# A change to a kernel

A Trainium2 kernel in raw Bass. Each change is traced through the code before it is run; then its result is given, and at the end why.

## The inputs

From the reference program:

~~~python
D_MODEL = 1024
BATCH = 1
SEQ = 512
DEPTH = 2
N_A_LAYERS = DEPTH // 2
N_B_LAYERS = DEPTH - N_A_LAYERS
D_FF = ((8 * D_MODEL // 3 + 255) // 256) * 256
N_FFN_PER_LAYER = 2
POOL_WINDOWS = (2, 4, 8, 16)
POOL_GROUPS = len(POOL_WINDOWS)
POOL_GROUP_DIM = D_MODEL // POOL_GROUPS
ATTN_GROUPS = ((128, 1), (512, 4), (2048, 16))
N_ATTN_GROUPS = len(ATTN_GROUPS)
HEAD_DIM = 64
HEADS_PER_GROUP = D_MODEL // (2 * HEAD_DIM)
QKV_WIDTH = N_ATTN_GROUPS * HEADS_PER_GROUP * HEAD_DIM
O_WIDTH = HEADS_PER_GROUP * HEAD_DIM
ROPE_THETA = 10000.0
N_NORMS_PER_LAYER = 6
RMS_EPS = 1e-6
NEG_BIG = -1e30
CTX_LEN = 256
GRID_W = 64
N_MIXERS = 4
GROUP_W = D_MODEL // N_MIXERS
D_MIX = GROUP_W * N_MIXERS
HG_DK = 64
HG_DV = 64
HG_HEADS = GROUP_W // HG_DV
HG_CHUNK = 64
GA_HEADS = GROUP_W // HEAD_DIM
GA_KV = GA_HEADS // 2
DF_V = 64
DF_QK = DF_V // 2
DF_HEADS = GROUP_W // DF_V
WN_HEADS = GROUP_W // HEAD_DIM
WN_KV = WN_HEADS // 2
WINDOW = 128
Q_BLOCK = 128
LN_EPS = 1e-5
def setup_inputs(seed=0):
    out = dict(first_inputs(seed))
    for name, value in second_inputs(seed + 1).items():
        if name != "x":
            out[name + "_2"] = value
    return out
def setup_inputs(seed=0):
    import zlib
    import numpy as np
    out = dict(_drawn_inputs(seed))
    spreads = {}
    factors = {'ctx_2': 8.0,
     'c_ctx_2': 4.564,
     'b_ada_2': 7.286,
     'hg_lb_logits_2': 8.0,
     'hg_norm_g_2': 8.0,
     'ga_q_norm_g_2': 8.0,
     'ga_k_norm_g_2': 8.0,
     'df_lambda_2': 8.0,
     'df_subln_g_2': 8.0,
     'wn_sink_2': 8.0}
    for name, (base, spread) in spreads.items():
        noise = np.random.default_rng([zlib.crc32(name.encode()), seed]).standard_normal(out[name].shape)
        drawn = base * np.exp(spread * noise) if base else spread * noise
        out[name] = __import__('jax').numpy.asarray(drawn.astype(out[name].dtype))
    for name, factor in factors.items():
        out[name] = (out[name] * factor).astype(out[name].dtype)
    return out
~~~

## The kernel

This version passes the check below. Parts that the changes do not touch are left out, as marked.

~~~python
import math
from contextlib import ExitStack, nullcontext
import numpy as np
import concourse.bass as bass
from concourse import mybir
from concourse.alu_op_type import AluOpType as ALU
F32 = mybir.dt.float32
F32R = mybir.dt.float32r
BF16 = mybir.dt.bfloat16
I32 = mybir.dt.int32
ACT = mybir.ActivationFunctionType
AX = mybir.AxisListType
P = 128
D = 1024
KC = D // P
SEQ, CTX = 512, 256
TOK = SEQ + CTX
HALF = TOK // 2
D_FF = 2816
FC = D_FF // P
FF_PARTS = (8, 8, 6)
DEPTH = 2
EPS, LN_EPS = 1e-6, 1e-5
NEG = -1e30
HEAD = 64
A_WIN = (128, 128, 128)
A_DIL = (1, 4, 16)
A_HEADS = 8
GRID_W = 64
POOL_WINDOWS = (2, 4, 8, 16)
PAD = 16
LEVELS = 7
ALPHA = (2.0 * DEPTH) ** 0.25
NQ = TOK // P
LQ = SEQ // P
TILE = KC * P
RAW, SPLIT = 4, 2
FOUR = 4 * P
GROUPS = DEPTH * 3 * D // FOUR
ADA_FFNS = ((0, 1), (1, 0), (1, 1))
PAR_WIDTHS = {
# ... lines 42 to 49 left out
NPAR = _at
CON_WIDTHS = {"ident": P, "ones": P, "blk": P, "rot32": P, "rot16": P, "rot8": P, "invf": 1, "cnt": 4 * PAD,
# ... lines 52 to 56 left out
NCON = CON_AT["cos16"]
NTAB = _at - NCON
MASKS = ("ident", "g0diag", "g0prev", "g1diag", "g1off", "g2diag", "g2off", "wprev", "wnext", "blk32")
NMASK = len(MASKS) * P
NLOW = LEVELS - 1
BLK = 32
NLEV = 2 * NLOW * BLK
# ... lines 64 to 120 left out
    def pool():
        plan.extend(("cols", "pool_w_in", (0,), m * P) for m in range(KC))
        plan.extend(("group", g) for g in (0, 2))
        plan.extend(("cols", "pool_w_out", (0,), m * P) for m in range(KC))
    def attention():
        for hp in range(A_HEADS // 2):
            for g in range(3):
                plan.append(("cols", "attn_w_q", (0,), (g * 4 + hp) * P))
                plan.append(("cols", "w_k", (), (g * 4 + hp) * P))
                plan.append(("cols", "w_v", (), (g * 4 + hp) * P))
        plan.extend(("attn_o", m) for m in range(0, KC, 2))
# ... lines 132 to 158 left out
IS_ADA = [t[0] == "ada" for t in tile_plan()]
NT = len(IS_ADA)
LOADED = [n for n, ada in enumerate(IS_ADA) if not ada]
NS = len(LOADED)
# ... lines 163 to 175 left out
def turns(engine, times):
    return engine.Fori(0, times) if times > 1 else nullcontext(0)
# ... lines 178 to 189 left out
        elif t[0] == "mix_o":
            w = a["w_out_2"][t[1]][:, t[2] * P:(t[2] + 1) * P].reshape(4, 4, HEAD, P)
            w = np.stack([w[0], w[1][[0, 2, 1, 3]], w[2], w[3][[0, 2, 1, 3]]])
        elif t[0] == "group":
            w = a["pool_w_group"][0, t[1]:t[1] + 2].reshape(2, 2, P, 2, P).transpose(0, 3, 1, 2, 4)
        else:
            w = a["attn_w_o"][0][:, t[1] * P:(t[1] + 2) * P].reshape(4, P, 2, P).transpose(2, 0, 1, 3)
        w = w.reshape(-1, P, P)
        out[n, :, :len(w)] = w.transpose(1, 0, 2)
    return out.reshape(NT * P, TILE)
def lay_out_parameters(a):
    fm = lambda v: v.reshape(-1, P).T
    both = lambda v: np.concatenate([v, v], 1).T
    every = lambda v: np.broadcast_to(v.reshape(1, -1), (P, v.size))
    cc = np.stack([a["c_2"][0], a["c_ctx_2"]]).reshape(2, KC, P).transpose(2, 1, 0).reshape(P, -1)
    parts = {
        "norm": fm(a["norm_gain"]), "kv": fm(a["kv_norm_gain"]), "pscale": fm(a["pool_scale"]),
        "bada": fm(a["b_ada_2"]), "lng": fm(a["ln_g_2"]), "lnb": fm(a["ln_b_2"]), "cc": cc,
        "lb": fm(a["hg_lb_logits_2"]), "hgn": both(a["hg_norm_g_2"]), "gaq": both(a["ga_q_norm_g_2"]),
        "gak": both(a["ga_k_norm_g_2"]), "dfg": both(a["df_subln_g_2"]), "sink": every(a["wn_sink_2"]),
        "dfl": every(a["df_lambda_2"]),
    }
    return np.concatenate([parts[n] for n in PAR_WIDTHS], 1)
def dilated_units():
    units = []
    for i in range(LQ):
        for h in range(2):
            blocks = [(0, j, "g0diag" if j == i else "g0prev") for j in range(max(i - 1, 0), i + 1)]
            for g in (1, 2):
                blocks += [(g, j, f"g{g}diag" if j == i else f"g{g}off") for j in range(i + 1)]
            units.append((i, h, blocks))
    return units
def all_keys(i):
    return [(0, j, None) for j in (range(NQ) if i < LQ else range(LQ, NQ))]
def window_keys(i):
    near = [(0, j, {-1: "wprev", 0: None, 1: "wnext"}[j - i]) for j in range(i - 1, i + 2) if 0 <= j < LQ]
    return (near if i < LQ else []) + [(0, j, None) for j in range(LQ, NQ)]
class Tally:
    def __init__(self):
        self.n = {}
    def take(self, name, k=1):
        at = self.n.get(name, 0)
        self.n[name] = at + k
        return at
    def at(self, name):
        return self.n.get(name, 0)
WORK = 9664
CONST_LOADS = 4 + KC
MAGIC = 1.5 * 2.0 ** 23
C1, C2, C3 = 6.28125, 0.0019350051879882812, 3.0199159819567529e-07
PI_IN = 3.1415925
def build(nc, wts, par, con, tab, masks, levels, pos, x, ctx_in, out, scratch, stop=None):
    ctx = ExitStack()
    with ctx:
        def sb(name, shape, dt=F32):
            return ctx.enter_context(nc.sbuf_tensor(name, shape, dt))
        def sem(name):
            return ctx.enter_context(nc.semaphore(name))
        raw = sb("raw", [P, RAW, TILE])
        wh = sb("wh", [P, SPLIT, TILE], F32R)
        wl = sb("wl", [P, SPLIT, TILE], F32R)
        xh = sb("xh", [P, KC, TOK], F32R)
        xl = sb("xl", [P, KC, TOK], F32R)
        ah = sb("ah", [P, KC * TOK], F32R)
        al = sb("al", [P, KC * TOK], F32R)
        hc = sb("hc", [P, KC, TOK])
        tb = sb("tb", [P, NTAB])
        mk = sb("mk", [P, NMASK], BF16)
        lev = sb("lev", [P, 2, NLOW, BLK], BF16)
        pr = sb("pr", [P, NPAR])
        cn = sb("cn", [P, NCON])
        ada = sb("ada", [P, DEPTH, 24, 2])
        sm = sb("sm", [P, 128])
        work = sb("work", [P, WORK])
        ps = ctx.enter_context(nc.psum_tensor("ps", [P, 8, 512], F32))
        ada_all = ada[:, :, :, :].rearrange("p l m s -> p (l m) s")
        def col(name, i=0, n=1):
            return pr[:, PAR_AT[name] + i:PAR_AT[name] + i + n]
        def const(name, n=None):
            return cn[:, CON_AT[name]:CON_AT[name] + (n or CON_WIDTHS[name])]
        def mask(name):
            return mk[:, MASKS.index(name) * P:(MASKS.index(name) + 1) * P]
        ident, ones = const("ident"), const("ones")
        eps_c, ln_eps_c, one_c, pi2_c = sm[:, 0:1], sm[:, 1:2], sm[:, 2:3], sm[:, 3:4]
        mx, negm, den, rden = sm[:, 4:6], sm[:, 6:8], sm[:, 8:11], sm[:, 11:13]
        esink, lamc, lnlb, ln1lb = sm[:, 13:16], sm[:, 16:18], sm[:, 22:26], sm[:, 26:30]
        hs, sd = sm[:, 32:44], sm[:, 44:56]
        lt = sm[:, 64:96]
        def ahk(k, n=SEQ):
            return ah[:, k * n:(k + 1) * n]
        def alk(k, n=SEQ):
            return al[:, k * n:(k + 1) * n]
        def area(at, n):
            assert at + n <= WORK, (at, n)
            return work[:, at:at + n]
        fo = area(0, KC * SEQ).rearrange("p (k t) -> p k t", k=KC)
# ... lines 286 to 319 left out
        def runs(n):
            return [(0, HALF), (HALF, HALF)] if n == TOK else [(0, n)]
        def in_runs(v, n):
            return v[:, 0:n].rearrange("p (b t) -> p b t", b=len(runs(n)))
        def banks(b, n):
            return ps[:, b:b + len(runs(n)), 0:runs(n)[0][1]]
        def tokens(what, layer):
            return SEQ if layer == DEPTH - 1 and what in "qg" else TOK
        PHASES = [("ffn", 0, 0), ("pool",), ("ffn", 0, 1), ("keep",), ("ffn", 1, 0), ("dilated",), ("ffn", 1, 1)]
# ... lines 329 to 332 left out
        PHASES = PHASES[:stop]
        H_TOTAL = KC * (1 + sum(p[0] in ("ffn", "pool", "dilated", "mix") for p in PHASES))
        q2, sg2, o2 = area(0, TOK), area(TOK, TOK), area(2 * TOK, TOK)
        ta, tbuf = area(3 * TOK, 512), area(3 * TOK + 512, 512)
        sq2 = area(3 * TOK, TOK)
        k2, v2 = area(3 * TOK + 1024, TOK), area(4 * TOK + 1024, TOK)
        P2AT = 5 * TOK + 1024
        fv1, fv2 = area(4608, SEQ), area(P2AT, TOK)
        sq_q, sz, sk, sv, sg, so, sz2 = (area(i * TOK, TOK) for i in range(7))
        se, sw = area(7 * TOK, TOK), area(8 * TOK, TOK)
        SX = 7 * TOK
        levels_of = [area(SX + i * LEVELS * P, LEVELS * P) for i in range(2)]
        SX += 2 * LEVELS * P
        qi = [area(SX + i * P, P) for i in range(3)]
        kd = [area(SX + (3 + i) * P, P) for i in range(2)]
        kdt = [area(SX + (5 + i) * P, P) for i in range(2)]
        state = area(SX + 7 * P, P)
        near = [area(SX + (8 + 2 * i) * P, 2 * P).rearrange("p (h t) -> p h t", h=2) for i in range(2)]
        far = [area(SX + (12 + 2 * i) * P, 2 * P).rearrange("p (h t) -> p h t", h=2) for i in range(2)]
        SX += 16 * P
        lowp = area(SX, 2 * NLOW * BLK).rearrange("p (h l t) -> p h l t", h=2, l=NLOW)
        lows = area(SX + 2 * NLOW * BLK, 2 * BLK).rearrange("p (h t) -> p h t", h=2)
        def level(s, l):
            return levels_of[s % 2][:, l * P:(l + 1) * P]
        def order(way):
            return [LQ, LQ + 1, 0, 1, 2, 3] if way == 0 else [5, 4, 3, 2, 1, 0]
        def has_output(t, layer):
            return t < out_tiles(layer)
        def attention(kind, layer=0):
            units = []
            if kind == "dilated":
                for i, h, blocks in dilated_units():
                    units.append(dict(i=i, part=HEAD * h, width=HEAD, blocks=blocks, h=h, add=False))
            else:
                for i in range(out_tiles(layer)):
                    for h in range(2):
                        keys = window_keys(i) if kind == "window" else all_keys(i)
                        for m in range(2 if kind == "diff" else 1):
                            w = HEAD // 2 if kind == "diff" else HEAD
                            units.append(dict(i=i, part=HEAD * h + w * m, width=w, blocks=keys, h=h, add=m == 1))
            return units
        def out_tiles(layer):
            return NQ if layer < DEPTH - 1 else LQ
        def buffers(kind):
            if kind == "dilated":
                q = lambda u, g: qk1[u["part"]:u["part"] + u["width"], 2 * g, u["i"] * P:(u["i"] + 1) * P]
                k = lambda u, g, j, n: qk1[u["part"]:u["part"] + u["width"], 2 * g + 1, j * P:(j + n) * P]
                v = lambda u, g, j: v1[:, g, j * P + HEAD * u["h"]:j * P + HEAD * (u["h"] + 1)]
                p = [area(4608, 1280)]
                pt = [area(4608 + 1280 * (s + 1), 1280) for s in range(2)]
                o = t1.rearrange("p s t -> p (s t)")[:, 0:SEQ]
            else:
                q = lambda u, g: q2[u["part"]:u["part"] + u["width"], u["i"] * P:(u["i"] + 1) * P]
                k = lambda u, g, j, n: k2[u["part"]:u["part"] + u["width"], j * P:(j + n) * P]
                v = lambda u, g, j: v2[:, j * P + HEAD * u["h"]:j * P + HEAD * (u["h"] + 1)]
                p = [area(P2AT + TOK * s, TOK) for s in range(2)]
                pt = [area(P2AT + TOK * (s + 2), TOK) for s in range(2)]
                o = o2
            return q, k, v, p, pt, o
        def slot(i, unit):
            n = len(unit["blocks"]) * P
            at = 2 * 512 if i % 2 == 0 else 7 * 512 - max(n, 1024)
            return ps[:, :, :].rearrange("p b n -> p (b n)")[:, at:at + n]
        def over(unit):
            return len(unit["blocks"]) > 8
        def o_psum(i, kind):
            return ps[:, 7 if i % 2 or kind == "dilated" else 4, 0:HEAD]
        def groups(unit):
            n = len(unit["blocks"])
            return [range(a, min(a + 4, n)) for a in range(0, n, 4)]
        def pass_tiles(kind, hp):
            if kind == "diff":
                return "qkvg"
            return "kvqg" if hp == 0 else "qg"
        def tiles_of(name, *rest):
            if name == "attend":
                return len(pass_tiles(*rest[1:]))
            if name == "ffn":
                return 2 * FC + len(FF_PARTS) * KC
            return dict(pool=2 * KC + 2, keep=0, dilated=9 * (A_HEADS // 2) + KC // 2, ada=0, scan=5, mix=KC)[name]
        def has_ada(layer, i):
            return (layer, i) in ADA_FFNS
        def halves(v, l):
            n = 1 << l
            v = v.rearrange("p (a c) -> p a c", c=2 * n)
            return v[:, :, 0:n], v[:, :, n:2 * n]
        def far_products(way):
            out_ = []
            for l, s0, q0, n in ((6, 0, 64, 64), (5, 0, 32, 32), (5, 64, 96, 32)):
                if way:
                    s0, q0 = q0, s0
                out_.append((slice(s0, s0 + n), slice(q0, q0 + n), l))
            return out_
        def hs_of(layer):
            return hs[:, 0:2 * out_tiles(layer)]
        def lnsq(k):
            return area(k % 2 * TOK, TOK)
        def x_parts(layer=None):
            n = SEQ if layer is None else TOK
            src = (lambda k: tt[:, k % 2, :]) if layer is None else (lambda k: area(k % 2 * TOK, TOK))
            return [(src(k), xh[:, k, 0:n], xl[:, k, 0:n]) for k in range(KC)]
        def kv_parts():
            return [(tt[:, k % 2, :], ahk(k), alk(k)) for k in range(KC)]
# ... lines 436 to 440 left out
            def load(n, src, slot_, i, per):
                ada = IS_ADA[n - RAW]
                sp.wait_ge(ada_done if ada else lo_done, i * per[ada] + (freed[ada] + 1))
                freed[ada] += 1
                sp.dma_start(raw[:, slot_, :], src).then_inc(raw_in[slot_], 16)
# ... lines 446 to 465 left out
        def _(pool):
            c = Tally()
            def remainder(n):
                pool.wait_ge(hi_done, n + 1)
                pool.tensor_tensor(wl[:, n % SPLIT, :], raw[:, LOADED[n] % RAW, :], wh[:, n % SPLIT, :].bitcast(F32),
                                   ALU.subtract).then_inc(lo_done, 1)
# ... lines 472 to 501 left out
            def low_parts(parts, ready):
                for src, hi, lo in parts:
                    pool.wait_ge(part_hi, c.take("part") + 1)
                    pool.tensor_tensor(lo, src, hi.bitcast(F32), ALU.subtract).then_inc(ready, 1)
            used = 2
            for name, *rest in PHASES:
                if name in ("ffn", "pool", "dilated", "ada"):
                    remainders(used)
                    low_parts(x_parts(rest[0] if name == "ada" else None), x_ready)
                if name == "dilated":
                    low_parts(kv_parts(), a_ready)
                used += tiles_of(name, *rest)
# ... lines 514 to 518 left out
        def _(act):
            c = Tally()
            def own(ins):
                c.take("own")
                ins.then_inc(act_own, 1)
                act.wait_ge(act_own, c.at("own"))
            def give(ins, s, name):
                c.take(name)
                ins.then_inc(s, 1)
            def get(s, name, k=1):
                c.take(name, k)
                act.wait_ge(s, c.at(name))
            def hi(n):
                if n < NS:
                    at = LOADED[n]
                    act.wait_ge(raw_in[at % RAW], 16 * (at // RAW + 1))
                    act.activation(wh[:, n % SPLIT, :], raw[:, at % RAW, :], ACT.Copy).then_inc(hi_done, 1)
            def tile():
                n = c.take("tile")
                act.wait_ge(tile_done, n + 1)
                hi(n + 2)
                return n
            def tiles_loop(k):
                n0 = c.take("tile", k)
                loop_tiles(n0, k // 4, lambda i, n, j: None)
# ... lines 544 to 553 left out
            def exp_ln_tables():
                act.preload_act_table_set("natural_log_exp_and_others")
            def square(src):
                n = c.take("sq")
                if n >= 2:
                    act.wait_ge(sq_used, n - 1)
                act.activation(sq[:, n % 2, :], src, ACT.Square).then_inc(sq_ready, 1)
            def rstd(bank, scale=1.0 / D, bias=None):
                own(act.activation(bank, bank, ACT.Ln, bias=bias if bias is not None else eps_c, scale=scale))
                act.activation(bank, bank, ACT.Exp, scale=-0.5).then_inc(rstd_ready, 1)
            def norm_bank():
                return ps[:, 4 + c.take("norm") % 2, :]
            def norm(sem_, at, src):
                for k in range(KC):
                    act.wait_ge(sem_, at(k))
                    square(src(k))
                act.wait_ge(sq_used, c.at("sq"))
                rstd(norm_bank())
            def high_parts(parts):
                for src, hi, lo in parts:
                    act.wait_ge(part_ready, c.take("part") + 1)
                    act.activation(hi, src, ACT.Copy).then_inc(part_hi, 1)
            def h_squares():
                base = c.at("h")
                norm(h_ready, lambda k: base + k + 1, lambda k: hc[:, k, 0:SEQ])
                high_parts(x_parts())
            def f_squares():
                n = c.at("tile")
                norm(taken, lambda k: n - KC + k + 1 + 4, lambda k: fo[:, k, :])
            def ffn(layer, i):
                h_squares()
                for part in FF_PARTS:
                    def silu(i, n, j):
                        if j % 2 == 0:
                            act.wait_ge(taken, i * 4 + (n + 1))
                            act.activation(sil[:, j // 2, :], ps[:, n % 4, :], ACT.Silu).then_inc(sil_ready, 1)
                    n0 = c.take("tile", 2 * part)
                    loop_tiles(n0, part // 2, silu)
                    if part != FF_PARTS[-1]:
                        tiles_loop(KC)
                exp_ln_tables()
                for m in range(KC):
                    tile()
                    if m:
                        act.wait_ge(taken, c.at("tile") - 1 + 4)
                        square(fo[:, m - 1, :])
                act.wait_ge(taken, c.at("tile") + 4)
                square(fo[:, KC - 1, :])
                act.wait_ge(sq_used, c.at("sq"))
                rstd(norm_bank())
                c.take("h", KC)
            def pool():
                h_squares()
                tiles_loop(KC)
                tile(), tile()
                tiles_loop(KC)
                f_squares()
                c.take("h", KC)
            def keep():
                act.wait_ge(h_ready, c.at("h") + KC)
                act.dma_start(scratch, hc[:, :, 0:SEQ]).then_inc(h0_out, 16)
            def attend(kind, scale, sink=None, layer=0):
                units = attention(kind, layer)
                q, k, v, p, pt, o = buffers(kind)
                lag = 0 if kind == "dilated" else 1
                u0, g0 = c.at("unit"), c.at("group")
                ends = []
                for u in units:
                    ends.append(g0 + len(groups(u)) + (ends[-1] - g0 if ends else 0))
                def evacuate(i):
                    for b, blocks in enumerate(groups(units[i])):
                        c.take("group")
                        if b % 2 == 0:
                            act.wait_ge(pt_full, c.at("group"))
                            if i >= 2:
                                act.wait_ge(o_full, u0 + i - 1)
                            n = len(blocks) * P
                            act.activation(pt[i % 2][:, blocks[0] * P:blocks[0] * P + n],
                                           ps[:, (c.at("group") - 1) % 2, 0:n], ACT.Copy).then_inc(pt_act, 1)
                for i, u in enumerate(units):
                    n = len(u["blocks"]) * P
                    act.wait_ge(neg_ready, u0 + i + 1)
                    if i >= len(p):
                        act.wait_ge(pt_full, ends[i - len(p)])
                    if sink is not None:
                        own(act.activation(esink[:, i % 3:i % 3 + 1], sink(u), ACT.Exp, bias=negm[:, i % 2:i % 2 + 1]))
                    act.activation(p[i % len(p)][:, 0:n], slot(i, u), ACT.Exp, bias=negm[:, i % 2:i % 2 + 1],
                                   scale=scale, accum_out=den[:, i % 3:i % 3 + 1]).then_inc(p_ready, 1)
                    if i >= lag:
                        evacuate(i - lag)
                if lag:
                    evacuate(len(units) - 1)
                c.take("unit", len(units))
            def dilated():
                h_squares()
                act.dma_start(t1[:, 1, :].bitcast(I32), pos).then_inc(cond_in, 16)
                act.wait_ge(h0_out, 16)
                act.dma_start(fo, scratch).then_inc(h0_in, 16)
                for s in range(2):
                    get(d2a, "d2a")
                    give(act.activation(cs1[:, s, :], t1[:, 0, :], ACT.Sin), a2d, "a2d")
                exp_ln_tables()
                norm(h0_in, lambda k: 16, lambda k: fo[:, k, :])
                high_parts(kv_parts())
                for hp in range(A_HEADS // 2):
                    for j in range(9):
                        tile()
                    attend("dilated", HEAD ** -0.5)
                for m in range(0, KC, 2):
                    tile()
                n = c.at("tile")
                norm(taken, lambda k: n - 4 + k // 2 + 1 + 4, lambda k: fo[:, k, :])
                act.dma_start(tb[:, :], tab).then_inc(cond_in, 16)
                c.take("h", KC)
            def nsp(e):
                own(act.activation(e, e, ACT.Exp, scale=-1.0))
                give(act.activation(e, e, ACT.Ln, bias=one_c), a2d, "a2d")
            def ada_phase(layer):
                high_parts(x_parts(layer))
                if layer == 0:
                    get(d2a, "d2a")
                    nsp(lt[:, 8:12])
                    get(d2a, "d2a")
                    give(act.activation(lt[:, 16:16 + 2 * DEPTH], lt[:, 16:16 + 2 * DEPTH], ACT.Exp), a2d, "a2d")
            def decays(s, t, way, layer):
                if s >= 3:
                    act.wait_ge(step_full, s - 2)
                if s >= 2:
                    act.wait_ge(turned, s - 1)
                b = sz[:, t * P:(t + 1) * P]
                last = t * P + (P - 1 if way == 0 else 0)
                act.activation(qi[s % 3], b, ACT.Exp)
                ins = act.activation(kd[s % 2], b, ACT.Exp, scale=-1.0, bias=sz[:, last:last + 1])
                if has_output(t, layer):
                    act.wait_ge(dist_ready, c.take("dist") + 1)
                    own(act.activation(levels_of[s % 2], levels_of[s % 2], ACT.Abs))
                    ins = act.activation(levels_of[s % 2], levels_of[s % 2], ACT.Exp, scale=-1.0)
                ins.then_inc(decay_ready, 1)
# ... lines 692 to 724 left out
            def head_norm(v, n_tok):
                get(d2a, "d2a")
                give(act.activation(sq2[:, 0:n_tok], v[:, 0:n_tok], ACT.Square), a2p, "a2p")
                get(p2a, "p2a")
                b = banks(6, n_tok)
                own(act.activation(b, b, ACT.Ln, bias=eps_c, scale=1.0 / HEAD))
                give(act.activation(b, b, ACT.Exp, scale=-0.5), a2d, "a2d")
# ... lines 732 to 771 left out
            hi(0), hi(1)
            run = dict(ffn=ffn, pool=pool, keep=keep, dilated=dilated, ada=ada_phase, scan=scan, attend=attend_phase, mix=mix)
            for name, *rest in PHASES:
                run[name](*rest)
        @block.tensor
        def _(pe):
            c = Tally()
            def give(ins, s, name):
                c.take(name)
                ins.then_inc(s, 1)
            def get(s, name, k=1):
                c.take(name, k)
                pe.wait_ge(s, c.at(name))
            def mm3(outs, s, k, hi, lo, cols, start, stop):
                for w, x_, first, last in ((wh, hi, start, False), (wh, lo, False, False), (wl, hi, False, stop)):
                    for out_, at in zip(outs, cols):
                        ins = pe.matmul(out_, w[:, s, k * P:(k + 1) * P], x_(k, at), start=first, stop=last)
                return ins
            def settle():
                if c.at("tile"):
                    pe.wait_ge(taken, c.at("tile") + 4)
# ... lines 793 to 808 left out
            def tile():
                n = c.take("tile")
                pe.wait_ge(lo_done, n + 1)
                return n
            def pair():
                n = tile()
                pe.wait_ge(taken, n + 3)
                return n, [2 * (n % 2), 2 * (n % 2) + 1]
# ... lines 817 to 833 left out
            def turn_ada():
                pe.wait_ge(ada_taken, c.at("ada group") + 1)
                for m in range(16):
                    ins = pe.matmul(ps[:, 7, 2 * m:2 * m + 2], ada_rows[:, m * P:(m + 1) * P], const("ident", 2)[0:2, :], start=True, stop=True)
                give(ins, p2d, "p2d")
# ... lines 839 to 842 left out
            def add_squares(k):
                n = c.take("sq")
                if k == 0:
                    c.take("norm")
                pe.wait_ge(sq_ready, n + 1)
                pe.matmul(ps[:, 4 + (c.at("norm") - 1) % 2, :], ones, sq[:, n % 2, :],
                          start=k == 0, stop=k == KC - 1).then_inc(sq_used, 1)
            def norm():
                for k in range(KC):
                    add_squares(k)
            def wait_x():
                c.take("x", KC)
                pe.wait_ge(x_ready, c.at("x"))
# ... lines 856 to 864 left out
            def first_two_chunks():
                n = c.at("tile")
                first_two([([(n + j) % 4], [(0, SEQ)]) for j in range(2)])
            def wait_a(k):
                c.take("a", k)
                pe.wait_ge(a_ready, c.at("a"))
            def ffn(layer, i):
                norm()
                settle()
                first_two_chunks()
                for number, part in enumerate(FF_PARTS):
                    chunks(2 * part - (2 if number == 0 else 0), KC, x_hi, x_lo)
                    wait_a(part)
                    if part != FF_PARTS[-1]:
                        if has_ada(layer, i):
                            down_and_ada(part)
                        else:
                            chunks(KC, part, a_hi, a_lo)
                for m in range(KC):
                    n = tile()
                    pe.wait_ge(taken, n + 1)
                    for k in range(part):
                        ins = mm3([ps[:, n % 4, :]], n % SPLIT, k, a_hi, a_lo, [0], k == 0, k == part - 1)
                    ins.then_inc(tile_done, 1)
                    if m:
                        add_squares(m - 1)
                add_squares(KC - 1)
                if has_ada(layer, i):
                    turn_ada()
            def pool():
                norm()
                settle()
                first_two_chunks()
                chunks(KC - 2, KC, x_hi, x_lo)
                wait_a(KC)
                for g2 in range(2):
                    n = tile()
                    settle_but_this(n)
                    for b in range(4):
                        g, m = 2 * g2 + b // 2, b % 2
                        for k in range(2):
                            blk = (b // 2) * 4 + m * 2 + k
                            for w, x_, first, last in ((wh, a_hi, k == 0, False), (wh, a_lo, False, False), (wl, a_hi, False, k == 1)):
                                ins = pe.matmul(ps[:, b, :], w[:, n % SPLIT, blk * P:(blk + 1) * P], x_(2 * g + k, 0), start=first, stop=last)
                    ins.then_inc(tile_done, 1)
                wait_x()
                settle()
                chunks(KC, KC, x_hi, x_lo)
                norm()
            def settle_but_this(n):
                pe.wait_ge(taken, n + 4)
            def attend(kind, layer=0):
                units = attention(kind, layer)
                q, k, v, p, pt, o = buffers(kind)
                lag = 0 if kind == "dilated" else 1
                u0 = c.at("unit")
                evacuated = c.n.setdefault("evacuated", [])
                def scores(i):
                    u = units[i]
                    if i >= 2:
                        pe.wait_ge(p_ready, u0 + i - 1)
                    if i >= 1 and over(u) and over(units[i - 1]):
                        pe.wait_ge(p_ready, u0 + i)
                    for b, (g, j, m) in enumerate(u["blocks"]):
                        out_ = slot(i, u)[:, b * P:(b + 1) * P]
                        ins = pe.matmul(out_, q(u, g), k(u, g, j, 1), start=True, stop=m is None)
                        if m is not None:
                            ins = pe.matmul(out_, mask("ident"), mask(m), start=False, stop=True)
                    ins.then_inc(s_full, 1)
                def transposes(i):
                    u = units[i]
                    pe.wait_ge(p_ready, u0 + i + 1)
                    for b, blocks in enumerate(groups(u)):
                        g = c.take("group")
                        name = "pt_act" if b % 2 == 0 else "pt_dve"
                        if len(evacuated) >= 2:
                            s, count = evacuated[-2]
                            pe.wait_ge(pt_act if s == "pt_act" else pt_dve, count)
                        c.take(name)
                        evacuated.append((name, c.at(name)))
                        for a, blk in enumerate(blocks):
                            ins = pe.transpose(ps[:, g % 2, a * P:(a + 1) * P], p[i % len(p)][:, blk * P:(blk + 1) * P], ident)
                        ins.then_inc(pt_full, 1)
                def values(i, last_group):
                    u = units[i]
                    for s, count in evacuated[last_group - len(groups(u)):last_group]:
                        pe.wait_ge(pt_act if s == "pt_act" else pt_dve, count)
                    back = 1 if kind == "dilated" else 2
                    if i >= back:
                        pe.wait_ge(o_taken, u0 + i - back + 1)
                    n = len(u["blocks"])
                    for b, (g, j, m) in enumerate(u["blocks"]):
                        ins = pe.matmul(o_psum(i, kind), pt[i % 2][:, b * P:(b + 1) * P], v(u, g, j), start=b == 0, stop=b == n - 1)
                    ins.then_inc(o_full, 1)
                scores(0)
                ends = []
                for i in range(len(units)):
                    if i + 1 < len(units):
                        scores(i + 1)
                    transposes(i)
                    ends.append(len(evacuated))
                    if i >= lag:
                        values(i - lag, ends[i - lag])
                if lag:
                    values(len(units) - 1, ends[-1])
                c.take("unit", len(units))
            def rotate(src, matrix):
                n = c.take("rot")
                give(pe.matmul(ps[:, 6 + n % 2, :], matrix, src, start=True, stop=True), p2d, "p2d")
            def turn_outputs(o, tiles, banks):
                for i in range(tiles):
                    at = (i % (tiles // len(banks))) * P
                    ins = pe.transpose(ps[:, banks[i // (tiles // len(banks))], at:at + P], o[:, i * P:(i + 1) * P], ident)
                give(ins, p2d, "p2d")
            def turn_values(src, tiles, banks):
                get(d2p, "d2p")
                turn_outputs(src, tiles, banks)
            def dilated():
                norm()
                norm()
                wait_x()
                wait_a(KC)
                for hp in range(A_HEADS // 2):
                    settle()
                    for g in range(3):
                        for what in range(3):
                            n = tile()
                            pe.wait_ge(taken, n + 1)
                            hi, lo = (x_hi, x_lo) if what == 0 else (a_hi, a_lo)
                            for k in range(KC):
                                ins = mm3([ps[:, n % 4, :]], n % SPLIT, k, hi, lo, [0], k == 0, k == KC - 1)
                            ins.then_inc(tile_done, 1)
                            if what == 0 and g:
                                turn_values(fv1, LQ, [5])
                            if what:
                                pe.wait_ge(taken, n + 4)
                                rotate(qk1[:, 2 * g + what - 1, :], const("rot32"))
                    turn_values(fv1, LQ, [5])
                    get(d2p, "d2p")
                    settle()
                    attend("dilated")
                    get(d2p, "d2p")
                    turn_outputs(buffers("dilated")[5], LQ, [4])
                wait_a(A_HEADS // 2)
                for m in range(0, KC, 2):
                    n, bb = pair()
                    for b in range(2):
                        for k in range(4):
                            blk = b * 4 + k
                            for w, x_, first, last in ((wh, ah, k == 0, False), (wh, al, False, False), (wl, ah, False, k == 3)):
                                ins = pe.matmul(ps[:, bb[b], :], w[:, n % SPLIT, blk * P:(blk + 1) * P],
                                                x_[:, (KC + k) * SEQ:(KC + k + 1) * SEQ], start=first, stop=last)
                    ins.then_inc(tile_done, 1)
                norm()
            def wide(hi, lo, n_tok=TOK):
                n, bb = pair()
                for k in range(KC):
                    ins = mm3([ps[:, b, 0:w] for b, (_, w) in zip(bb, runs(n_tok))], n % SPLIT, k, hi, lo,
                              runs(n_tok), k == 0, k == KC - 1)
                ins.then_inc(tile_done, 1)
                return n
# ... lines 1026 to 1130 left out
            get(a2p, "a2p")
            run = dict(ffn=ffn, pool=pool, keep=lambda: None, dilated=dilated, ada=lambda layer: None, scan=scan, attend=attend_phase, mix=mix)
            for name, *rest in PHASES:
                run[name](*rest)
        @block.vector
        def _(dve):
            c = Tally()
            def own(ins):
                c.take("own")
                ins.then_inc(dve_own, 1)
                dve.wait_ge(dve_own, c.at("own"))
            def give(ins, s, name):
                c.take(name)
                ins.then_inc(s, 1)
                dve.wait_ge(s, c.at(name))
            def signal(s, name):
                c.take(name)
                dve.sem_inc(s, 1)
            def get(s, name, k=1):
                c.take(name, k)
                dve.wait_ge(s, c.at(name))
            def tile():
                n = c.take("tile")
                dve.wait_ge(tile_done, n + 1)
                return n
            def took(ins, n):
                ins.then_inc(taken, 1)
                dve.wait_ge(taken, n + 5)
            def split(src, hi, lo, s, name):
                own(dve.tensor_copy(hi, src))
                give(dve.tensor_tensor(lo, src, hi.bitcast(F32), ALU.subtract), s, name)
            def rstd():
                n = c.take("norm")
                dve.wait_ge(rstd_ready, c.take("rstd") + 1)
                return ps[:, 4 + n % 2, :]
            def to_parts(parts, ready, name, form):
                x0 = c.take(name, KC)
                for k, (t, hi, lo) in enumerate(parts):
                    if k >= 2:
                        dve.wait_ge(ready, x0 + k - 1)
                    form(k, t).then_inc(part_ready, 1)
            def normalised(src, gain):
                r = rstd()
                return lambda k, t: dve.scalar_tensor_tensor(t, src(k), gain(k), r, ALU.mult, ALU.mult)
            def x_from_h(gain):
                to_parts(x_parts(), x_ready, "x", normalised(lambda k: hc[:, k, 0:SEQ], gain))
            def add_f(gain):
                r = rstd()
                for k in range(KC):
                    t = tt[:, k % 2, :]
                    own(dve.scalar_tensor_tensor(t, fo[:, k, :], gain(k), r, ALU.mult, ALU.mult))
                    give(dve.tensor_tensor(hc[:, k, 0:SEQ], hc[:, k, 0:SEQ], t, ALU.add), h_ready, "h")
            def norm_gain(layer, i):
                return lambda k: col("norm", (layer * 6 + i) * KC + k)
# ... lines 1185 to 1244 left out
                        own(dve.tensor_tensor(pads[:, dst, PAD:], pads[:, src, PAD:], pads[:, src, PAD - step:PAD + SEQ - step], ALU.add))
                        src, step = dst, 2 * step
                    t = tt[:, 0, :]
                    own(dve.scalar_tensor_tensor(t[:, PAD:], pads[:, src, 2 * PAD:], 1.0 / w, pads[:, 0, 2 * PAD:], ALU.mult, ALU.subtract))
                    cnt = const("cnt")[:, (m // 2) * PAD:(m // 2 + 1) * PAD]
                    own(dve.tensor_tensor(t[:, 0:PAD], pads[:, src, PAD:2 * PAD], cnt, ALU.mult))
                    own(dve.tensor_tensor(t[:, 0:PAD], t[:, 0:PAD], pads[:, 0, PAD:2 * PAD], ALU.subtract))
                    split(t, ahk(m), alk(m), a_ready, "a")
                for g2 in range(2):
                    n = tile()
                    for b in range(4):
                        m = g2 * 4 + b
                        t = tt[:, b % 2, :]
                        ins = dve.tensor_scalar(t, ps[:, b, :], col("pscale", m), None, ALU.mult)
                        took(ins, n) if b == 3 else own(ins)
                        split(t, xh[:, m, 0:SEQ], xl[:, m, 0:SEQ], x_ready, "x")
                down_loop(True)
                add_f(norm_gain(0, 3))
            def divide_round(t, u, v):
                own(dve.tensor_scalar(u, t, MAGIC, None, ALU.add))
                own(dve.tensor_scalar(v, u, MAGIC, None, ALU.subtract))
            def rope_tables():
                get_pos = t1[:, 1, :].bitcast(I32)
                dve.wait_ge(cond_in, 32)
                ang, u, v = tt[:, 0, :], tt[:, 1, :], sq[:, 0, :]
                own(dve.tensor_copy(sq[:, 1, :], get_pos))
                own(dve.tensor_scalar(ang, sq[:, 1, :], const("invf"), None, ALU.mult))
                for s in range(2):
                    own(dve.tensor_scalar(u, ang, 1.0 / (2 * math.pi), 0.25 if s == 0 else 0.0, ALU.mult, ALU.add))
                    divide_round(u, v, u)
                    own(dve.scalar_tensor_tensor(v, u, -C1, ang, ALU.mult, ALU.add))
                    own(dve.scalar_tensor_tensor(v, u, -C2, v, ALU.mult, ALU.add))
                    own(dve.scalar_tensor_tensor(v, u, -C3, v, ALU.mult, ALU.add))
                    if s == 0:
                        own(dve.tensor_scalar(v, v, math.pi / 2, None, ALU.add))
                    else:
                        get(a2d, "a2d")
                    give(dve.tensor_scalar(t1[:, 0, :], v, PI_IN, -PI_IN, ALU.min, ALU.max), d2a, "d2a")
                get(a2d, "a2d")
            def rope(dst, bank, cos, sin, a, b):
                own(dve.tensor_tensor(a, dst, cos, ALU.mult))
                own(dve.tensor_tensor(b, bank, sin, ALU.mult))
                own(dve.tensor_tensor(dst, a, b, ALU.add))
            def attend(kind, scale, sink=None, minus=None, layer=0):
                units = attention(kind, layer)
                q, k, v, p, pt, o = buffers(kind)
                lag = 0 if kind == "dilated" else 1
                u0 = c.at("unit")
                g_at = [c.at("group")]
                def maximum(i):
                    n = len(units[i]["blocks"]) * P
                    z = i % 2
                    dve.wait_ge(s_full, u0 + i + 1)
                    own(dve.tensor_reduce(mx[:, z:z + 1], slot(i, units[i]), AX.X, ALU.max))
                    if sink is None:
                        ins = dve.tensor_scalar(negm[:, z:z + 1], mx[:, z:z + 1], -scale, None, ALU.mult)
                    else:
                        own(dve.tensor_scalar(mx[:, z:z + 1], mx[:, z:z + 1], scale, sink(units[i]), ALU.mult, ALU.max))
                        ins = dve.tensor_scalar(negm[:, z:z + 1], mx[:, z:z + 1], -1.0, None, ALU.mult)
                    give(ins, neg_ready, "neg")
                def evacuate(i):
                    for b, blocks in enumerate(groups(units[i])):
                        g = c.take("group")
                        if b % 2:
                            dve.wait_ge(pt_full, g + 1)
                            if i >= 2:
                                dve.wait_ge(o_full, u0 + i - 1)
                            n = len(blocks) * P
                            give(dve.tensor_copy(pt[i % 2][:, blocks[0] * P:blocks[0] * P + n], ps[:, g % 2, 0:n]), pt_dve, "pt_dve")
                def output(i):
                    u, z, y = units[i], i % 2, i % 3
                    dve.wait_ge(p_ready, u0 + i + 1)
                    if sink is not None:
                        own(dve.tensor_tensor(den[:, y:y + 1], den[:, y:y + 1], esink[:, y:y + 1], ALU.add))
                    own(dve.reciprocal(rden[:, z:z + 1], den[:, y:y + 1]))
                    dst = o[:, u["i"] * P + HEAD * u["h"]:u["i"] * P + HEAD * (u["h"] + 1)]
                    if u["add"]:
                        own(dve.tensor_scalar(rden[:, z:z + 1], rden[:, z:z + 1], minus, None, ALU.mult))
                    dve.wait_ge(o_full, u0 + i + 1)
                    if u["add"]:
                        ins = dve.scalar_tensor_tensor(dst, o_psum(i, kind), rden[:, z:z + 1], dst, ALU.mult, ALU.add)
                    else:
                        ins = dve.tensor_scalar(dst, o_psum(i, kind), rden[:, z:z + 1], None, ALU.mult)
                    give(ins, o_taken, "o_taken")
                maximum(0)
                for i in range(len(units)):
                    if i + 1 < len(units):
                        maximum(i + 1)
                    if i >= lag:
                        evacuate(i - lag)
                        output(i - lag)
                if lag:
                    evacuate(len(units) - 1)
                    output(len(units) - 1)
                c.take("unit", len(units))
            def dilated():
                x_from_h(norm_gain(1, 2))
                dve.wait_ge(x_ready, c.at("x"))
                rope_tables()
                to_parts(kv_parts(), a_ready, "a", normalised(lambda k: fo[:, k, :], lambda k: col("kv", k)))
                for hp in range(A_HEADS // 2):
                    for g in range(3):
                        for what in range(3):
                            n = tile()
                            took(dve.tensor_copy(fv1 if what == 2 else qk1[:, 2 * g + what, :], ps[:, n % 4, :]), n)
                            if what == 0 and g:
                                values_turned(v1[:, g - 1, :], 5, SEQ)
                            if what == 2:
                                signal(d2p, "d2p")
                            if what:
                                get(p2d, "p2d")
                                last = qk1[:, 2 * g + what - 1, :]
                                rope(last, ps[:, 6 + c.take("rot") % 2, :], cs1[:, 0, :], cs1[:, 1, :], t1[:, 0, :], t1[:, 1, :])
                    values_turned(v1[:, 2, :], 5, SEQ)
                    signal(d2p, "d2p")
                    attend("dilated", HEAD ** -0.5)
                    signal(d2p, "d2p")
                    get(p2d, "p2d")
                    split(ps[:, 4, :], ahk(KC + hp), alk(KC + hp), a_ready, "a")
                for m in range(0, KC, 2):
                    n = tile()
                    b = 2 * (n % 2)
                    took(dve.tensor_copy(fo[:, m:m + 2, :], ps[:, b:b + 2, :]), n)
                add_f(norm_gain(1, 3))
            def ada_phase(layer):
                if layer == 0:
                    own(dve.tensor_scalar(ada[:, :, KC:2 * KC, :], ada[:, :, KC:2 * KC, :], 1.0, None, ALU.add))
                    dve.wait_ge(cond_in, 48)
                def modulated(k, t):
                    for s, (at, w) in enumerate(((0, SEQ), (SEQ, CTX))):
                        ins = dve.tensor_scalar(t[:, at:at + w], hc[:, k, at:at + w], ada[:, layer, KC + k, s:s + 1], ada[:, layer, k, s:s + 1], ALU.mult, ALU.add)
                    return ins
                to_parts(x_parts(layer), x_ready, "x", modulated)
                if layer == 0:
                    own(dve.tensor_tensor(lt[:, 0:4], col("lb", 4, 4), col("lb", 0, 4), ALU.subtract))
                    give(dve.scalar_tensor_tensor(lt[:, 8:12], lt[:, 0:4], -1.0, lt[:, 0:4], ALU.mult, ALU.max), d2a, "d2a")
                    get(a2d, "a2d")
                    own(dve.tensor_scalar(lt[:, 4:8], lt[:, 0:4], -1.0, 0.0, ALU.mult, ALU.min))
                    own(dve.tensor_scalar(lt[:, 0:4], lt[:, 0:4], 0.0, None, ALU.min))
                    own(dve.tensor_tensor(lnlb, lt[:, 0:4], lt[:, 8:12], ALU.subtract))
# ... lines 1385 to 1397 left out
            def take_wide(dst, n_tok=TOK):
                n = tile()
                took(dve.tensor_copy(in_runs(dst, n_tok), banks(2 * (n % 2), n_tok)), n)
            def values_turned(dst, b, n):
                get(p2d, "p2d")
                own(dve.tensor_copy(in_runs(dst, n), banks(b, n)))
# ... lines 1404 to 1419 left out
            def log_forget(z, out_):
                give(dve.scalar_tensor_tensor(se, z, -1.0, z, ALU.mult, ALU.max), d2a, "d2a")
                get(a2d, "a2d")
                own(dve.scalar_tensor_tensor(out_, z, 0.0, se, ALU.min, ALU.subtract))
# ... lines 1424 to 1580 left out
            c.take("h", KC)
            run = dict(ffn=ffn_phase, pool=pool, keep=lambda: None, dilated=dilated, ada=ada_phase, scan=scan, attend=attend_phase, mix=mix)
            for name, *rest in PHASES:
                run[name](*rest)
_PROGRAM_INPUTS = ("wts", "par", "con", "tab", "masks", "levels", "pos", "x", "ctx")
# ... lines 1586 to 1599 left out
def program(nc, arrays, stop=None):
    args = []
    for name in _PROGRAM_INPUTS:
        v = arrays[name]
        args.append(nc.dram_tensor(name + "_dram", v.shape, mybir.dt.from_np(v.dtype), kind="ExternalInput").ap())
    out = nc.dram_tensor("out_dram", (D, SEQ), F32, kind="ExternalOutput").ap()
    scratch = nc.dram_tensor("kept_dram", (P, KC, SEQ), F32, kind="Internal").ap()
    build(nc, *args, out, scratch, stop=stop)
# ... lines 1608 to 1616 left out
~~~

## The check

Each version is built for the chip and then run in the instruction-level simulator with its race detector on. The run must end, and the outputs must be finite and agree with the reference within bounds. A version can fail by a data race, a semaphore race, a deadlock, NaN or inf, wrong values, a read of memory that it has not written, or a refusal by the build. The simulator fills memory that was never written with NaN and refuses most reads of bytes that still belong to an earlier tile.

## Change 1, to the kernel above

~~~diff
--- before.py
+++ after.py
@@ -615,7 +615,6 @@
             def attend(kind, scale, sink=None, layer=0):
                 units = attention(kind, layer)
                 q, k, v, p, pt, o = buffers(kind)
-                lag = 0 if kind == "dilated" else 1
                 u0, g0 = c.at("unit"), c.at("group")
                 ends = []
                 for u in units:
@@ -639,10 +638,9 @@
                         own(act.activation(esink[:, i % 3:i % 3 + 1], sink(u), ACT.Exp, bias=negm[:, i % 2:i % 2 + 1]))
                     act.activation(p[i % len(p)][:, 0:n], slot(i, u), ACT.Exp, bias=negm[:, i % 2:i % 2 + 1],
                                    scale=scale, accum_out=den[:, i % 3:i % 3 + 1]).then_inc(p_ready, 1)
-                    if i >= lag:
-                        evacuate(i - lag)
-                if lag:
-                    evacuate(len(units) - 1)
+                    if i >= 1:
+                        evacuate(i - 1)
+                evacuate(len(units) - 1)
                 c.take("unit", len(units))
             def dilated():
                 h_squares()
@@ -916,7 +914,6 @@
             def attend(kind, layer=0):
                 units = attention(kind, layer)
                 q, k, v, p, pt, o = buffers(kind)
-                lag = 0 if kind == "dilated" else 1
                 u0 = c.at("unit")
                 evacuated = c.n.setdefault("evacuated", [])
                 def scores(i):
@@ -963,10 +960,9 @@
                         scores(i + 1)
                     transposes(i)
                     ends.append(len(evacuated))
-                    if i >= lag:
-                        values(i - lag, ends[i - lag])
-                if lag:
-                    values(len(units) - 1, ends[-1])
+                    if i >= 1:
+                        values(i - 1, ends[i - 1])
+                values(len(units) - 1, ends[-1])
                 c.take("unit", len(units))
             def rotate(src, matrix):
                 n = c.take("rot")
@@ -1288,7 +1284,6 @@
             def attend(kind, scale, sink=None, minus=None, layer=0):
                 units = attention(kind, layer)
                 q, k, v, p, pt, o = buffers(kind)
-                lag = 0 if kind == "dilated" else 1
                 u0 = c.at("unit")
                 g_at = [c.at("group")]
                 def maximum(i):
@@ -1330,12 +1325,11 @@
                 for i in range(len(units)):
                     if i + 1 < len(units):
                         maximum(i + 1)
-                    if i >= lag:
-                        evacuate(i - lag)
-                        output(i - lag)
-                if lag:
-                    evacuate(len(units) - 1)
-                    output(len(units) - 1)
+                    if i >= 1:
+                        evacuate(i - 1)
+                        output(i - 1)
+                evacuate(len(units) - 1)
+                output(len(units) - 1)
                 c.take("unit", len(units))
             def dilated():
                 x_from_h(norm_gain(1, 2))
~~~

### Trace

1. Hunks in diff order.
 - Scalar-engine `attend`, first hunk: the `lag` name goes.
 - Scalar-engine `attend`, second hunk: `evacuate(i - lag)` becomes `evacuate(i - 1)` for `i >= 1`, plus one last call. It touches `pt[i % 2]`, PSUM banks 0 and 1, `pt_full`, `o_full`, `pt_act`.
 - Tensor-engine `attend`, two hunks: `lag` goes; `values(i - 1, ends[i - 1])` follows `transposes(i)`, plus one last call. It touches `pt`, bank 7 for dilated, `o_taken`, `o_full`.
 - Vector-engine `attend`, two hunks: `lag` goes; `evacuate(i - 1)` and `output(i - 1)` follow `maximum(i + 1)`. It touches `pt`, `den`, `rden`, `o`, `pt_dve`, `o_taken`.
 - The other kinds had `lag` equal to 1 already, so only `kind == "dilated"` changes order: lag 0 becomes lag 1. No wait is removed.

2. Sizes of the dilated units. `dilated_units` with `LQ = 4` gives two units (h = 0, 1) per i. Group 0 contributes `range(max(i - 1, 0), i + 1)`; groups 1 and 2 contribute i + 1 blocks each.
 - i = 0: 1 + 1 + 1 = 3 blocks, so 1 transpose group (units 0, 1).
 - i = 1: 2 + 2 + 2 = 6 blocks, so 2 groups (units 2, 3).
 - i = 2: 2 + 3 + 3 = 8 blocks, so 2 groups (units 4, 5).
 - i = 3: 2 + 4 + 4 = 10 blocks, so 3 groups of 4, 4, 2 (units 6, 7).
 With g0 = 0 in the first `attend`, `ends` is 1, 2, 4, 6, 8, 10, 13, 16. The first head pair of `dilated` is the first attention in `PHASES`, so `evacuated` starts empty and u0 = 0.

3. Buffers for dilated: `p = [area(4608, 1280)]`, so len(p) = 1, while `pt` has 2 slots. The Scalar engine therefore waits at `if i >= len(p): act.wait_ge(pt_full, ends[i - len(p)])`, that is, `pt_full >= ends[i-1]` for every i >= 1. This wait stands before the `Exp` of unit i, and the new `evacuate(i - 1)` stands after it. Question: can all transposes of unit i-1 finish before the Scalar engine has evacuated any group of unit i-1? The next steps test this.

4. The Tensor engine's side: in `transposes`, `if len(evacuated) >= 2: s, count = evacuated[-2]` and a wait on `pt_act` or `pt_dve`. The entry for the current group is appended afterwards, so group g waits for evacuation of group g-2. Even b within a unit belongs to `pt_act`, odd b to `pt_dve`.

5. First trips.
 - Unit 0: group 0, no wait. The Scalar engine at i = 0 does Exp 0 and no evacuation.
 - i = 1: `pt_full >= 1` is met, Exp 1, then `evacuate(0)` raises `pt_act` to 1. Transposes(1): group 1, only one entry in the list, no wait.
 - i = 2: `pt_full >= 2` is met, Exp 2, `evacuate(1)` raises `pt_act` to 2. Transposes(2): group 2 needs group 0, group 3 needs group 1; both are given.
 The first trips run.

6. Middle trip, unit 4 (groups 6 and 7). Group 6 needs group 4 (unit 3, Scalar engine) and group 7 needs group 5 (unit 3, Vector engine). The Scalar engine runs `evacuate(3)` at i = 4, right after Exp 4, and the Vector engine runs it at its i = 4 after `maximum(5)`. `maximum(5)` needs `s_full >= 6`; `scores(5)` waits `p_ready >= 4`, met by Exp 3. A two-group unit needs only groups of earlier units, so the one-unit lag holds there. The Scalar engine's `pt_full >= 8` at i = 5 is then met.

7. Unit 6, the first with three groups (10, 11, 12).
 - At i = 6 the Scalar engine waits `pt_full >= ends[5] = 10`. Groups 8 and 9 of unit 5 need 6 and 7 of unit 4, evacuated at i = 5. It does Exp 6 (`p_ready` = 7), then `evacuate(5)`: group 8 needs `pt_full >= 9` and `o_full >= 4`, the latter given by `values(3)` in the Tensor engine's trip 4. Group 8 is copied.
 - The Tensor engine at i = 6: `scores(7)` waits `p_ready >= 6` and, both units being over 8 blocks, `p_ready >= 7`. Both are met.
 - Group 10 needs group 8: given. Group 11 needs group 9 by `pt_dve`: the Vector engine does `maximum(7)` (`s_full >= 8`, given), then `evacuate(5)`, given. `pt_full` reaches 12.
 - Group 12 needs `evacuated[-2]`, which with entries 0 to 11 is group 10, a `pt_act` entry. Group 10 is the first group of unit 6, copied by the Scalar engine's `evacuate(6)`.

8. The Scalar engine at i = 7: `neg_ready >= 8` is met by `maximum(7)`. Then `act.wait_ge(pt_full, ends[6])` needs 13. `pt_full` is 12 and the 13th increment is that of group 12. `evacuate(6)` comes in program order after Exp 7, thus after this wait. So the Scalar engine waits for group 12 and group 12 waits for the Scalar engine. The Vector engine is in `output(5)`, waiting `o_full >= 6`, which is `values(5)`, behind `transposes(6)` on the Tensor engine. No other engine increments `pt_act` or `pt_full` in the printed lines. The suspicion is a closed cycle. The Trainium skill, on hangs, names an unsatisfiable set of semaphore waits as a usual cause.

9. Whether something fails before that point.
 - `pt[i % 2]`: `evacuate(i)` waits `o_full >= i - 1`, so `values(i-2)`, the earlier reader of the slot, has finished.
 - Bank 7: `values(i)` waits `o_taken >= i` because `back = 1`, which `output(i-1)` gives. The Vector engine reaches `output(i-1)` at its trip i, before `values(i)` is needed, so no cycle is added there.
 - `den[i % 3]`: Exp i waits `neg_ready >= i + 1`; `maximum(i)` follows `output(i-3)` on the Vector engine, where `give` waits for completion. The slot is free.
 - `negm[i % 2]`: `maximum(i+1)` follows `scores(i+1)`, which waits for Exp i-1. Ordered.
 - Single `p`: Exp i waits for all transposes of unit i-1. That is the wait which closes the cycle, but it keeps the bytes safe.
 - Score slots: unit 6 spans columns 1024 to 2303 and unit 7 spans 2304 to 3583, both in bank 4. `scores(7)` waits for Exp 6, so no collision arises.

10. Weighing. No race, new operand or unwritten read shows up before unit 7 of the first dilated head pair. The cycle between group 12's wait on `pt_act` and the Scalar engine's wait on `pt_full >= 13` uses only fixed counts and in-order streams, so it should be met on every schedule. The forecast is a deadlock in `attend("dilated", ...)`, at units 6 and 7.

Verdict before the run: it deadlocks (chance of passing: 2 in 100).

### Result

The version deadlocked.

~~~text
DeadlockException: Deadlock detected!
simulate(): machine quiescent with 13 timeline(s) still parked — deadlock:
  Core 0: ACT waits for PE, PE waits for ACT.
  The program has branches, so an instruction said to be still to come may never run.
  Core 0: ACT is stuck at I-3131 (Activation, kernel.py:639): pt_full (Sem132) is 12 and must be >= 13. PE I-9550 (Matmult, kernel.py:943) would add 1, but comes 1 instruction after I-9549, where PE is stuck; 323 more instructions would add to it.
  Core 0: PE is stuck at I-9549 (Matmult, kernel.py:943): pt_act (Sem133) is 6 and must be >= 7. ACT I-3134 (Activation, kernel.py:630) would add 1, but comes 2 instructions after I-3131, where ACT is stuck; 193 more instructions would add to it.
  Core 0: PL is stuck at I-1340 (TensorTensor, kernel.py:480): hi_done (Sem106) is 233 and must be >= 234. ACT I-3146 (Activa
~~~

## Trying a fix

Step 8 found it: ACT awaits `pt_full` 13 (shown 12), while PE, before group 12, awaits `pt_act` 7 (shown 6). Lagged `evacuate(i - 1)` behind a one-slot `Exp` closes the cycle. That copy must come first; a second `p` slot overruns `WORK`, ending at 9728.

~~~diff
--- before.py
+++ after.py
@@ -632,4 +632,6 @@
                 for i, u in enumerate(units):
                     n = len(u["blocks"]) * P
+                    if i >= 1 and len(p) == 1:
+                        evacuate(i - 1)
                     act.wait_ge(neg_ready, u0 + i + 1)
                     if i >= len(p):
@@ -639,5 +641,5 @@
                     act.activation(p[i % len(p)][:, 0:n], slot(i, u), ACT.Exp, bias=negm[:, i % 2:i % 2 + 1],
                                    scale=scale, accum_out=den[:, i % 3:i % 3 + 1]).then_inc(p_ready, 1)
-                    if i >= 1:
+                    if i >= 1 and len(p) > 1:
                         evacuate(i - 1)
                 evacuate(len(units) - 1)
~~~

Group 10 is copied before ACT waits for 13, so group 12 can run. Group 11 needs group 9 from DVE, whose `maximum(7)` needs only Exp 6. Units 6 and 7 then drain, with `values` and `output` still one unit behind. The new mix of orders could close another cycle or expose a race across head pairs, but the `o_full` and `o_taken` waits stay and the counts match, so a pass is expected. Chance of passing: 90 in 100.

The patched version passed the check.

The run confirms that the cycle is gone and that the mixed order ends with right values (not run on a chip). The patch cures the fault but, for "dilated", returns ACT to its old order; PE and DVE keep the lag. "must come first" is too strong: with a second `p` slot and a larger `WORK`, if SBUF has the room, Exp 7 would wait for 10 instead of 13. "needs only Exp 6" is false: `maximum(7)` also follows `output(4)`.

## Why change 1 failed

The rule comes from the code's counts: a unit of three groups needs its own first group evacuated before its last can be transposed, and a one-slot `p` needs all of them transposed before the next `Exp`. In the passing kernel lag 0 protected this, since `evacuate(6)` stood before Exp 7. A chip would hang too (not run), since both waits are unsatisfiable, a cause of hangs the Trainium skill names.

The trace in hindsight. Steps 7 and 8 decided it, and they hold. The two PE instructions in the message fit the two blocks of group 12. The result settles the question of step 3: a three-group unit cannot finish its transposes before its first evacuation. Step 8 limited its claim about `pt_act` and `pt_full` to the printed lines; the message names only ACT and PE in the cycle. The patched version passed, so the lags kept on PE and DVE hide no second fault under this check; the pass says nothing about a lagged ACT.

To carry over. When a change delays the evacuation of a unit by one trip, check the largest unit: if it has more transpose groups than the PSUM banks they rotate through, and the delayed evacuation stands behind the next write of a single `p` buffer, which waits for all its transposes, a cycle closes.
